# A change to a kernel

A Trainium2 kernel in raw Bass. Each change is traced through the code before it is run; then its result is given, and at the end why.

## The inputs

From the reference program:

~~~python
D_MODEL = 1024
BATCH = 1
SEQ = 1024
DEPTH = 1
N_HEADS_ATTN = 8
N_KV_HEADS = 2
GQA_GROUP = N_HEADS_ATTN // N_KV_HEADS
HEAD_DIM = 64
D_ATTN = N_HEADS_ATTN * HEAD_DIM
D_KV = N_KV_HEADS * HEAD_DIM
N_CONV_GROUPS = 8
D_CONV = D_MODEL - D_ATTN
CONV_WIDTH = 3
CMP_BLOCK = 32
CMP_STRIDE = 16
CMP_HIDDEN = 2 * HEAD_DIM
SEL_BLOCK = 64
SEL_TOPK = 16
WINDOW = 512
Q_CHUNK = 64
D_FF = 2816
FFN_CONV_WIDTH = 3
EPS = 1e-6
NEG = -1e30
BIG = 1e30
PROJ_WIDTHS = [D_ATTN] + [D_KV] * 6 + [3 * N_HEADS_ATTN] + [D_CONV] * 3
W_IN_COLS = sum(PROJ_WIDTHS)
kernel_name = "hymba_nsa_shortconv_convffn"
_drawn_inputs = setup_inputs
def setup_inputs(seed: int = 0) -> dict:
    key = jax.random.key(seed)
    ks = jax.random.split(key, 24)
    nrm = lambda k, shape, s: jax.random.normal(k, shape, jnp.float32) * s
    gain = lambda k, shape: 1.0 + 0.02 * jax.random.normal(k, shape, jnp.float32)
    L = DEPTH
    return {
        "x": nrm(ks[0], (BATCH, SEQ, D_MODEL), 1.0),
        "norm_mix_g": gain(ks[1], (L, D_MODEL)),
        "w_in": nrm(ks[2], (L, D_MODEL, W_IN_COLS), D_MODEL ** -0.5),
        "pos_ck": nrm(ks[3], (L, CMP_BLOCK, HEAD_DIM), 0.1),
        "w_ck1": nrm(ks[4], (L, CMP_BLOCK * HEAD_DIM, CMP_HIDDEN), (CMP_BLOCK * HEAD_DIM) ** -0.5),
        "w_ck2": nrm(ks[5], (L, CMP_HIDDEN, HEAD_DIM), CMP_HIDDEN ** -0.5),
        "pos_cv": nrm(ks[6], (L, CMP_BLOCK, HEAD_DIM), 0.1),
        "w_cv1": nrm(ks[7], (L, CMP_BLOCK * HEAD_DIM, CMP_HIDDEN), (CMP_BLOCK * HEAD_DIM) ** -0.5),
        "w_cv2": nrm(ks[8], (L, CMP_HIDDEN, HEAD_DIM), CMP_HIDDEN ** -0.5),
        "conv_mix_w": nrm(ks[9], (L, CONV_WIDTH, D_CONV), CONV_WIDTH ** -0.5),
        "norm_out_attn_g": gain(ks[10], (L, D_ATTN)),
        "norm_out_conv_g": gain(ks[11], (L, D_CONV)),
        "w_out": nrm(ks[12], (L, D_ATTN + D_CONV, D_MODEL), (D_ATTN + D_CONV) ** -0.5),
        "norm_ffn_g": gain(ks[13], (L, D_MODEL)),
        "w_gate": nrm(ks[14], (L, D_MODEL, D_FF), D_MODEL ** -0.5),
        "w_up": nrm(ks[15], (L, D_MODEL, D_FF), D_MODEL ** -0.5),
        "ffn_conv_w": nrm(ks[16], (L, FFN_CONV_WIDTH, D_FF), FFN_CONV_WIDTH ** -0.5),
        "ffn_conv_b": nrm(ks[17], (L, D_FF), 0.01),
        "w_down": nrm(ks[18], (L, D_FF, D_MODEL), D_FF ** -0.5),
        "norm_final_g": gain(ks[19], (D_MODEL,)),
    }
def setup_inputs(seed=0):
    import zlib
    import numpy as np
    out = dict(_drawn_inputs(seed))
    spreads = {}
    factors = {'pos_ck': 8.0,
     'norm_out_attn_g': 14.555,
     'norm_out_conv_g': 14.884,
     'norm_ffn_g': 4.824,
     'ffn_conv_b': 28.11,
     'norm_final_g': 8.034}
    for name, (base, spread) in spreads.items():
        noise = np.random.default_rng([zlib.crc32(name.encode()), seed]).standard_normal(out[name].shape)
        drawn = base * np.exp(spread * noise) if base else spread * noise
        out[name] = __import__('jax').numpy.asarray(drawn.astype(out[name].dtype))
    for name, factor in factors.items():
        out[name] = (out[name] * factor).astype(out[name].dtype)
    return out
~~~

## The kernel

This version passes the check below. Parts that the changes do not touch are left out, as marked.

~~~python
import numpy as np
import concourse.bass as bass
from concourse import mybir
from contextlib import ExitStack
F32 = mybir.dt.float32
F32R = mybir.dt.float32r
BF16 = mybir.dt.bfloat16
ALU = mybir.AluOpType
ACT = mybir.ActivationFunctionType
AX = mybir.AxisListType
P = 128
D = 1024
T = 1024
KT = D // P
TT = T // P
BANK = 512
HALVES = T // BANK
HEADS, KV, DH = 8, 2, 64
GROUP = HEADS // KV
DFF = 2816
FT = DFF // P
CMP_BLOCK, CMP_STRIDE = 32, 16
# ... lines 23 to 29 left out
EPS = 1e-6
# ... lines 31 to 39 left out
PAIRS = FT // 2
# ... lines 41 to 44 left out
P_GMIX, P_GOUT, P_GFFN, P_GFIN = 0, 8, 16, 24
# ... lines 46 to 57 left out
class Steps:
    def __init__(self, eng, sem):
        self.eng, self.sem, self.base, self.local, self.stack = eng, sem, 0, 0, []
    def add(self, ins):
# ... lines 62 to 73 left out
SEL, CMP, WIN = 0, 1, 2
# ... lines 75 to 101 left out
T_RING, T_BANK, O_BANK = 3, 4, 7
# ... lines 103 to 118 left out
FILL_PARTS, FILL_W = 4, T // 4
# ... lines 120 to 158 left out
def hybrid_layer(nc, xT, w_units, w_cmp1, w_cmp2, params_d, consts_d, masks_d, alibi_q, alibi_k, outT):
    with ExitStack() as ctx:
# ... lines 161 to 188 left out
        small = sb("small", [P, 56])
# ... lines 190 to 208 left out
        PS = ctx.enter_context(nc.psum_tensor("PS", [P, 8, BANK], F32))
        def par(c, n=1):
            return params[:, c:c + n] if isinstance(c, int) else params[:, bass.ds(c, n)]
# ... lines 212 to 221 left out
        KCMP, KSEL, KWIN, KEYS = 0, CW, CW + T, CW + 2 * T
# ... lines 223 to 315 left out
        x1_in, out_done = sem("x1_in"), sem("out_done")
# ... lines 317 to 320 left out
        ss_ready, ss_read, rt_ready, inv_rms_ready, rb_ready = (sem("ss_ready"), sem("ss_read"), sem("rt_ready"),
                                                             sem("inv_rms_ready"), sem("rb_ready"))
# ... lines 323 to 359 left out
        down_done, down_added = sem("down_done"), sem("down_added")
        x2sq_ready, acc2_ready, out_ready = sem("x2sq_ready"), sem("acc2_ready"), sem("out_ready")
        def at(base, coef, i, k):
            return (base + k) % RING, (base + k) // RING + (coef // RING) * i + 1, base + k + coef * i
        def norm_sums(acc, column=0, whole=True, bank=6):
# ... lines 365 to 378 left out
        def norm_dve(dve, steps, m, width, parts=1, bank=6):
# ... lines 380 to 386 left out
            nc.vector.tensor_scalar(small[:, 0:8], sums, 1.0 / width, EPS, ALU.mult, ALU.add).then_inc(ss_read, 1)
            dve.wait_ge(rt_ready, m + 1 + (m > 1))
            newton(steps).then_inc(inv_rms_ready, 1)
        def newton(steps, at=slice(0, 8)):
            v, root, r, rr, vrr, f, out = (small[:, c:c + 8][:, at] for c in (0, 8, 16, 32, 40, 48, 24))
            for ins in (lambda: nc.vector.reciprocal(r, root),
                        lambda: nc.vector.tensor_tensor(rr, r, r, ALU.mult),
                        lambda: nc.vector.tensor_tensor(vrr, rr, v, ALU.mult),
                        lambda: nc.vector.tensor_scalar(f, vrr, -0.5, 1.5, ALU.mult, ALU.add)):
                steps.add(ins())
                steps.settle()
            return nc.vector.tensor_tensor(out, f, r, ALU.mult)
# ... lines 399 to 402 left out
        def load(sp, base, coef, i, k):
            slot, held, n = at(base, coef, i, k)
            sp.wait_ge(unit_lo, n - RING + 1)
            src = w_units[n] if isinstance(n, int) else w_units[bass.ds(n, 1), :, :].rearrange("o p n -> (o p) n")
            cols = unit_cols(n)
            sp.dma_start(raw[:, slot, cols], src[:, cols]).then_inc(unit_in[slot], 16)
        def split_hi(act, base, coef, i, k, free=False):
# ... lines 410 to 413 left out
            cols = unit_cols(n)
            nc.scalar.activation(wh[:, slot, cols], raw[:, slot, cols], ACT.Copy).then_inc(unit_hi, 1)
        def split_lo(dve, base, coef, i, k, free=False):
# ... lines 417 to 420 left out
            cols = unit_cols(n)
            nc.vector.tensor_tensor(wl[:, slot, cols], raw[:, slot, cols], f32(wh[:, slot, cols]), ALU.subtract)\
                .then_inc(unit_lo, 1)
        def unit_tile(slot, p, hi, lo, kt, first, end):
            w_h, w_l = wh[:, slot, kt * P:(kt + 1) * P], wl[:, slot, kt * P:(kt + 1) * P]
            for h in range(HALVES):
                out, cols = PS[:, 2 * p + h, :], slice(h * BANK, (h + 1) * BANK)
                nc.tensor.matmul(out, w_h, hi(kt)[:, cols], start=first, stop=False)
                nc.tensor.matmul(out, w_h, lo(kt)[:, cols], start=False, stop=False)
            for h in range(HALVES):
                out, cols = PS[:, 2 * p + h, :], slice(h * BANK, (h + 1) * BANK)
# ... lines 432 to 450 left out
        ACC = F1[:, 4, :]
        SQ = [F1[:, 13, :], F1[:, 14, :]]
        LEFT, RIGHT = slice(0, BANK), slice(BANK, 2 * BANK)
        def half_of(h):
            return slice(h * BANK, (h + 1) * BANK)
        PRODUCTS = (("A11", "B11"), ("S2", "T2"), ("S1", "T1"), ("S3", "T3"), ("A12", "B21"), ("A22", "T4"), ("S4", "B22"))
        PRODUCT_BANK = (0, 1, 2, 1, 0, 3, 2)
        NP = len(PRODUCTS)
# ... lines 459 to 466 left out
        def operand(name, k, part):
# ... lines 468 to 476 left out
            return n(k + 4 * (name[1] == "2"))[:, RIGHT if name[2] == "2" else LEFT]
        def block_of(m, name):
            if name[0] == "S":
                return F1[:, X1 + 4 + int(name[1]) - 1, RIGHT]
# ... lines 481 to 483 left out
            return F1[:, X1 + 4 + b, LEFT] if m % 2 else raw[:, b // 2, half_of(b % 2)]
        def product_slot(w, n):
            s = (n + FIRST_SLOT) % SLOTS
            return w[:, s // 2, half_of(s % 2)]
        U3, U2 = raw[:, 2, LEFT], raw[:, 2, RIGHT]
        def folded(p, part):
            return 2 + 4 * (p - 1) + part
        DOWN = (("A11", "B11"), ("S1", "T1"), ("S2", "T2"), ("S4", "B22"), ("S3", "T3"), ("A12", "B21"), ("A22", "T4"))
        STEPS_DOWN = NP * PAIRS
        TAIL_K = 4
        HALF_D = KT // 2
        D1, D3 = F1[:, 4, LEFT], F1[:, 4, RIGHT]
        D2, D4 = PBm[:, 1024:1024 + BANK], PBm[:, 1024 + BANK:2048]
        def down_weight(w, v):
            return product_slot(w, NP * MATRICES + v)
        def down_raw(v):
            return raw[:, v % 4 // 2, half_of(v % 2)]
        def a_raw(n):
            return F1[:, X1 + 6 + n % 4 // 2, half_of(n % 2)]
        def a_part(n, part):
            s = n % 24
            return (R2[:, s, :] if s < 8 else R1[:, s - 8, :])[:, half_of(part)]
# ... lines 506 to 512 stand in the diff
        def final_add(n):
            return ADDS_OF_U2 + n + 1
        def square_slot(n):
            return SQ[n // 2 % 2][:, half_of(n % 2)]
        def acc2_count(n):
            h, k = divmod(n, KT)
            return sum(KT - 1 - s for s in TAIL_SUMS[:h]) + max(0, min(k, KT - 1 - TAIL_SUMS[h]))
        act_dram = nc.dram_tensor("gated", (NP, PAIRS, P, BANK), F32).ap()
        s_dram = nc.dram_tensor("weight_sums", (PAIRS, P, 4 * BANK), F32).ap()
# ... lines 522 to 528 left out
        def a_free(eng, n):
            if n < 8:
                eng.wait_ge(p_done, NP * (MATRICES - 1) + 3)
            elif n < 24:
# ... lines 533 to 535 left out
        def split_in_step(v):
            if v == 0:
                return [2, 3]
            if v == STEPS_DOWN - 5:
# ... lines 540 to 543 left out
        def _(sp):
# ... lines 545 to 567 left out
            for f in range(FILLS + 1):
                e, quarter = divmod(f, FILL_PARTS)
# ... lines 570 to 572 left out
                if f < FILLS:
                    if f > 1:
                        sp.wait_ge(fill_out, 16 * (f - 1))
                    sp.dma_start(fill_x[:, f % 2, :], xT[FILLED + e][:, fill_cols(quarter)]).then_inc(x_in[f % 2], 16)
                if f:
                    e, quarter = divmod(f - 1, FILL_PARTS)
                    sp.wait_ge(t_used, F_OF[f - 1] + 1)
                    sp.dma_start(part_dram[e][:, fill_cols(quarter)], fill_x[:, (f - 1) % 2, :]).then_inc(fill_out, 16)
# ... lines 581 to 595 left out
            def load_blocks(m, row):
                src = w_units[PAIR0 + 2 * m + row]
                if m == 1:
                    sp.dma_start(fill_blocks[:, 2 * row:2 * row + 2, :], src.rearrange("p (a b) -> p a b", a=2)).then_inc(blocks_in[1], 16)
# ... lines 600 to 602 left out
                else:
                    sp.dma_start(raw[:, row, :], src).then_inc(blocks_in[0], 16)
            def store_a(p, e, count):
                done = a_last if p == PAIRS - 1 else a_out
                sp.wait_ge(a_ready, count)
                if e:
                    sp.dma_start(act_dram[3][p], SA[1][:, LEFT]).then_inc(done, 16)
                    sp.dma_start(act_dram[5][p], SA[1][:, RIGHT]).then_inc(done, 16)
                else:
                    sp.dma_start(act_dram[0][p], SA[0][:, RIGHT]).then_inc(done, 16)
# ... lines 613 to 626 left out
            def load_down(v):
# ... lines 628 to 633 left out
                if name[0] == "S":
                    src = s_dram[k][:, (int(name[1]) - 1) * BANK:int(name[1]) * BANK]
                else:
                    src = w_units[DOWN0 + 2 * k + (name[2] == "2")][:, RIGHT if name[1] == "2" else LEFT]
                sp.dma_start(down_raw(v), src).then_inc(down_in[v % 4], 16)
            def load_a(n):
# ... lines 640 to 644 left out
                if n == 0:
                    sp.wait_ge(a_out, 48 * (PAIRS - 1))
                if n == PAIRS - 1:
                    sp.wait_ge(a_last, 48)
                if n == PAIRS:
                    sp.wait_ge(dt_out, 32 * (PAIRS - 1))
                if n == 2 * PAIRS - 1:
                    sp.wait_ge(dt_last, 32)
                sp.dma_start(a_raw(n), act_dram[q][k]).then_inc(a_in[n % 4], 16)
            sp.wait_ge(ws_out[0], 16 * ((PAIRS + 1) // 2))
            sp.wait_ge(ws_out[1], 16 * (PAIRS // 2))
# ... lines 656 to 659 left out
            for e in (1, 0):
                store_a(PAIRS - 1, e, folded(PAIRS - 1, 4 - e))
            for v in range(4, STEPS_DOWN):
                load_down(v)
                load_a(v)
                if 6 <= v < 6 + KT:
                    if v == 6:
                        sp.wait_ge(p_done, NP * MATRICES)
                        sp.wait_ge(a_last, 48)
                        sp.wait_ge(dt_made, 4 * PAIRS)
                    sp.dma_start(x2(v - 6), x1_dram[v - 6]).then_inc(x1_back, 16)
# ... lines 671 to 680 stand in the diff
            nc.gpsimd.memset(F1[:, ACCY, :], 0.0).then_inc(acc_clear, 1)
            pool.dma_start(masks[:, :], masks_d).then_inc(masks_in, 16)
            def load_weights(p):
                at = 4 * (p % 2)
                pool.dma_start(W2[:, at:at + 2, :], w_units[DOWN0 + 2 * p:DOWN0 + 2 * p + 2].rearrange("u p n -> p u n"))\
                    .then_inc(ws_in[p % 2], 16)
            def weight_sums(p):
                at = 4 * (p % 2)
                a11, a21, a12, a22 = (W2[:, at + n, cols] for n in (0, 1) for cols in (LEFT, RIGHT))
                s1, s2, s3, s4 = (W2[:, at + n, cols] for n in (2, 3) for cols in (LEFT, RIGHT))
# ... lines 691 to 693 left out
                nc.gpsimd.tensor_tensor(s1, a21, a22, ALU.add).then_inc(ws_made, 1)
# ... lines 695 to 701 left out
                if p + 2 < PAIRS:
# ... lines 703 to 708 left out
            for i in range(CONV_T):
                pool.wait_ge(conv_ready, i + 1)
                nc.gpsimd.tensor_tensor(F1[:, CT_S, :], F1[:, CT_S, :], F1[:, R_S, :], ALU.mult).then_inc(tapr_ready, 1)
# ... lines 712 to 714 left out
            pool.wait_ge(rb_ready, 2)
            for kv, c in ((0, P_POSK), (1, P_POSV)):
                nc.gpsimd.tensor_copy(RUNS[kv][:, :, :, CW], par(c, LEAD).rearrange("p (r o) -> p r o", o=1).broadcast_to([P, LEAD, KV])).then_inc(pos_in, 1)
                nc.gpsimd.tensor_copy(RUNS[kv][:, :, :, CW + 1:], par(c + LEAD, LEAD).rearrange("p (r o q) -> p r o q", o=1, q=1)
                                       .broadcast_to([P, LEAD, KV, 3])).then_inc(pos_in, 1)
            def query_tiles(g, half, h):
                tiles = slice(half * TT // 2, (half + 1) * TT // 2)
                return F1[0:DH, Q0 + 2 * g + h // 2, :].rearrange("p (i q) -> p i q", q=P)[:, tiles, :]
            def queries_again(g, half, h):
                src = query_tiles(g, half, h)
                nc.gpsimd.tensor_scalar(QB[half][0:DH, :, h, :], src, DH ** -0.5, None, ALU.mult).then_inc(qb_even, 1)
            def queries(g, half, h):
                src = query_tiles(g, half, h)
                if g:
                    pool.wait_ge(sc_ready, FREE_Q[1 + half])
                nc.gpsimd.tensor_scalar(QA[half][0:DH, :, h, :], src, DH ** -0.5, None, ALU.mult).then_inc(qp_hi, 1)
# ... lines 731 to 752 left out
            def gate_weights(n, which, h, count):
                g, i, _ = BLOCKS[n]
                part = lambda ap: ap.rearrange("p (b h) -> p b h", b=3)[:, which, h:h + count]
# ... lines 756 to 768 left out
            def weigh_compressed(n):
# ... lines 770 to 774 left out
                nc.gpsimd.tensor_tensor(e, e, weights(n, CMP, 0, GROUP).rearrange("p (h o) -> p h o", o=1)
                                        .broadcast_to([P, GROUP, CW]), ALU.mult).then_inc(ec_ready, 1)
# ... lines 777 to 784 left out
            nc.gpsimd.memset(ACC, 0.0).then_inc(acc_clear, 1)
# ... lines 786 to 798 left out
            def spread_silu(n, e):
                pool.wait_ge(silu_ready, n)
                nc.gpsimd.tensor_tensor(SA[e], SA[e], RB, ALU.mult).then_inc(sr_ready, 1)
            def sum_of(m, j):
# ... lines 803 to 810 left out
                if j == 1:
                    nc.gpsimd.tensor_tensor(a("S1"), a("A21"), a("A22"), ALU.add).then_inc(s_made, 1)
# ... lines 813 to 820 left out
            def act_sums(p):
# ... lines 822 to 824 left out
                nc.gpsimd.tensor_tensor(D1, SA[0][:, LEFT], SA[0][:, RIGHT], ALU.subtract).then_inc(dt_made, 1)
                nc.gpsimd.tensor_tensor(D3, SA[1][:, LEFT], SA[0][:, LEFT], ALU.subtract).then_inc(dt_made, 1)
                pool.wait_ge(dt_made, 4 * p + 1)
                nc.gpsimd.tensor_tensor(D2, SA[1][:, LEFT], D1, ALU.subtract).then_inc(dt_made, 1)
                pool.wait_ge(dt_made, 4 * p + 3)
                nc.gpsimd.tensor_tensor(D4, SA[1][:, RIGHT], D2, ALU.subtract).then_inc(dt_made, 1)
                pool.wait_ge(dt_made, 4 * p + 4)
                done = dt_last if p == PAIRS - 1 else dt_out
# ... lines 833 to 845 left out
                if m + 2 < MATRICES:
                    for j in range(1, 5):
                        sum_of(m + 2, j)
                spread_silu(m + 3, 1)
                spread_silu(m + 4, 0)
            act_sums(PAIRS - 1)
# ... lines 852 to 858 stand in the diff
                        nc.gpsimd.tensor_tensor(acc, square_slot(n - 1), square_slot(n), ALU.add).then_inc(acc2_ready, 1)
# ... lines 860 to 865 stand in the diff
                act.wait_ge(x_in[k], 16)
                nc.scalar.activation(h_hi(k), F1[:, k, :], ACT.Copy, scale=par(P_GMIX + k)).then_inc(g_hi, 1)
            def plain_square(k):
                if k > 2:
                    act.wait_ge(acc_ready, k - 2)
                dst = F1[:, 10, :] if k == 0 else F1[:, 8 + k % 2, :]
                nc.scalar.activation(dst, F1[:, k, :], ACT.Square).then_inc(sq_ready, 1)
# ... lines 873 to 882 left out
            act.wait_ge(rb_ready, 1)
            nc.scalar.activation(F1[:, R_S, :], pair(3), ACT.Copy).then_inc(r_ready, 1)
            nc.scalar.activation(F1[:, R2_S, :], pair(3), ACT.Square).then_inc(r_ready, 1)
            with act.Fori(0, CONV_T) as i:
                split_hi(act, 3, 3, i, 0)
                act.wait_ge(cu_ready, i + 1)
                nc.scalar.activation(F1[:, CT_S, :], F1[:, CU_S, :], ACT.Copy, scale=par(P_CONV + 3 * i + 2))\
# ... lines 890 to 892 left out
                nc.scalar.activation(F1[:, SQ_S, :], F1[:, bass.ds(Y0 + i, 1), :].rearrange("p o t -> p (o t)"),
                                     ACT.Square).then_inc(ysq_ready, 1)
# ... lines 895 to 897 left out
            act.wait_ge(ws_out[0], 16 * ((PAIRS + 1) // 2))
            act.wait_ge(ws_out[1], 16 * (PAIRS // 2))
# ... lines 900 to 921 left out
            def keys(g, half, part):
                rows, cols = slice(half * DH, (half + 1) * DH), slice(part * BANK, (part + 1) * BANK)
                nc.scalar.activation(KA[g][rows, KSEL + half * T:KSEL + (half + 1) * T][:, cols], F1[rows, K0 + 2 * g, cols],
                                     ACT.Copy).then_inc(k_hi, 1)
            def queries(g, half, h):
                tiles, rows = slice(half * TT // 2, (half + 1) * TT // 2), slice((h % 2) * DH, (h % 2 + 1) * DH)
                if g:
                    act.wait_ge(sc_ready, FREE_Q[1 + half])
                src = F1[rows, Q0 + 2 * g + h // 2, :].rearrange("p (i q) -> p i q", q=P)[:, tiles, :]
                nc.scalar.activation(QA[half][rows, :, h, :], src, ACT.Copy, scale=DH ** -0.5).then_inc(q_hi, 1)
                if h % 2:
                    nc.scalar.activation(QB[half][0:DH, :, h, :], src, ACT.Copy, scale=DH ** -0.5).then_inc(qb_odd, 1)
# ... lines 934 to 940 left out
            def values_hi(piece):
                act.wait_ge(vt_ready, 1)
                turned = pair(2).rearrange("p (j b d) -> p b j d", b=2, d=DH)
                for dst, b, tiles in VALUE_PIECES[piece]:
                    nc.scalar.activation(dst[:, :, 0:DH], turned[:, b, tiles, :], ACT.Copy).then_inc(v_hi, 1)
# ... lines 946 to 988 left out
            def split_step(s):
                n, br, j = STEPS[s]
                cols = turned_cols(br)
# ... lines 992 to 1049 left out
            def next_hi(d):
                nc.scalar.activation(n_hi(d), F1[:, X1 + d, :], ACT.Copy, scale=par(P_GFFN + d)).then_inc(n_hi_ready, 1)
            def residual_square(d):
# ... lines 1053 to 1055 left out
                nc.scalar.activation(SQ[0], F1[:, X1 + d, :], ACT.Square).then_inc(x1sq_ready, 1)
            def scaled(k):
                nc.scalar.activation(F1[:, X1 + k, :], F1[:, X1 + k, :], ACT.Copy, scale=par(P_GFFN + k)).then_inc(xg_ready, 1)
# ... lines 1059 to 1094 left out
            act.wait_ge(rb_ready, 3)
# ... lines 1096 to 1142 left out
            def a_split(n):
                act.wait_ge(a_in[n % 4], 16 * (n // 4 + 1))
                a_free(act, n)
                nc.scalar.activation(a_part(n, 0), a_raw(n), ACT.Copy).then_inc(da_hi, 1)
# ... lines 1147 to 1163 left out
            def squares(steps):
                for n in steps:
                    h, k = divmod(n, KT)
                    act.wait_ge(down_added, final_add(n))
                    if n > 3:
                        act.wait_ge(acc2_ready, acc2_count(max(n - 4, KT * ((n - 4) // KT) + 1)))
# ... lines 1170 to 1176 stand in the diff
                for n in split_in_step(v):
                    down_split(n)
                    a_split(n)
                if q == 4 and 4 <= k < 8:
                    squares([k - 4])
                if q == 5 and 1 <= k < 5:
                    squares([k + 3])
                if q == 6 and 1 <= k < 5:
# ... lines 1185 to 1192 stand in the diff
            def plain_lo(k):
                dve.wait_ge(g_hi, k + 1)
                nc.vector.scalar_tensor_tensor(h_lo(k), F1[:, k, :], par(P_GMIX + k), f32(h_hi(k)), ALU.mult, ALU.subtract)\
                    .then_inc(g_lo, 1)
            def plain_sum(k):
                dve.wait_ge(sq_ready, k + 1)
                if k > 1:
                    dve.wait_ge(acc_ready, k - 1)
                nc.vector.tensor_tensor(F1[:, 10, :], F1[:, 10, :], F1[:, 8 + k % 2, :], ALU.add).then_inc(acc_ready, 1)
            dve.wait_ge(params_in, 16)
            for k in range(KT):
# ... lines 1204 to 1206 left out
                elif k > RING:
# ... lines 1208 to 1211 left out
            norm_dve(dve, steps, 0, D)
            def evac(base, coef, i, k, slot):
                _, _, n = at(base, coef, i, k)
                dve.wait_ge(unit_done, n + 1)
                nc.vector.tensor_tensor(slot, pair((base + k) % 3), F1[:, R_S, :], ALU.mult).then_inc(qkv_ready, 1)
            dve.wait_ge(r_ready, 2)
            dve.wait_ge(acc_clear, 1)
            with dve.Fori(0, CONV_T) as i:
                steps.enter(i, CONV_T, 1)
# ... lines 1221 to 1223 left out
                nc.vector.tensor_tensor(F1[:, U_S, :], pair(0), F1[:, R2_S, :], ALU.mult).then_inc(u_ready, 1)
                dve.wait_ge(u_ready, i + 1)
                dve.wait_ge(unit_done, 3 * i + 2)
                nc.vector.tensor_tensor(cu, pair(1), F1[:, U_S, :], ALU.mult).then_inc(cu_ready, 1)
# ... lines 1228 to 1238 left out
                nc.vector.tensor_tensor(y, pair(2), tap, ALU.mult).then_inc(y_ready, 1)
                dve.wait_ge(ysq_ready, i + 1)
                nc.vector.tensor_tensor(F1[:, ACCY, :], F1[:, ACCY, :], F1[:, SQ_S, :], ALU.add).then_inc(accy_ready, 1)
# ... lines 1242 to 1246 left out
            dve.wait_ge(rb_ready, 2)
            for k in range(CONV_T):
                nc.vector.scalar_tensor_tensor(F1[:, Y0 + k, :], F1[:, Y0 + k, :], par(P_GOUT + 4 + k), pair(3),
                                               ALU.mult, ALU.mult).then_inc(yn_ready, 1)
# ... lines 1251 to 1265 left out
            def position_bias(kv):
# ... lines 1267 to 1269 left out
                nc.vector.tensor_tensor(hidc[:, kv, :, :], hidc[:, kv, :, :], HIDDEN[kv][:, 0], ALU.add).then_inc(posb_ready, 1)
            def gate_lo():
                slot, _, n = at(GATE_UNIT, 0, 0, 0)
                part = lambda ap, half: ap.rearrange("p (k c) -> p k c", c=P)[:, :, half * 3 * HEADS:(half + 1) * 3 * HEADS]
# ... lines 1274 to 1311 left out
            def keys(g, half, part):
                rows, other = slice(half * DH, (half + 1) * DH), slice((1 - half) * DH, (2 - half) * DH)
                cols = slice(KSEL + half * T + part * BANK, KSEL + half * T + (part + 1) * BANK)
# ... lines 1315 to 1318 left out
            def queries(g, half, h):
                tiles, e = slice(half * TT // 2, (half + 1) * TT // 2), h % 2
# ... lines 1321 to 1374 left out
            def over_compressed(n):
                _, i, _ = BLOCKS[n]
                cols = slice(CMP * GROUP, (CMP + 1) * GROUP)
# ... lines 1378 to 1387 left out
            def split_step(s):
                n, br, j = STEPS[s]
                cols = turned_cols(br)
# ... lines 1391 to 1458 left out
            def residual(d):
                split_lo(dve, OUT0 + d + 2, 0, 0, 0)
                dve.wait_ge(unit_done, OUT0 + d + 1)
                x1 = F1[:, X1 + d, :]
# ... lines 1463 to 1494 left out
            def taps(n, f, e, count):
# ... lines 1496 to 1501 left out
                nc.vector.scalar_tensor_tensor(T1[e][:, 2:], gate[:, 0:T - 2], par(P_FCW + 3 * f), T1[e][:, 2:],
                                               ALU.mult, ALU.add).then_inc(taps_ready, 1)
            def first_gate(e):
                dve.wait_ge(unit_done, FFN0 + 2 * e + 1)
                nc.vector.tensor_tensor(GR[e], pair(2 * e), RB, ALU.mult).then_inc(gr_ready, 1)
            def first_up(e):
                dve.wait_ge(unit_done, FFN0 + 2 * e + 2)
                dve.wait_ge(sr_ready, e + 1)
                nc.vector.tensor_tensor(SA[e], SA[e], pair(2 * e + 1), ALU.mult).then_inc(a_ready, 1)
# ... lines 1511 to 1526 left out
            def sum_u2(m):
                dve.wait_ge(p_done, NP * m + 2)
                dve.wait_ge(s1_made, m + 1)
                nc.vector.tensor_tensor(U2, PS[:, 4 * (m % 2) + 1, :], U3, ALU.add).then_inc(u2_made, 1)
            def sum_u3(m):
                dve.wait_ge(p_done, NP * m + 4)
                dve.wait_ge(u2_made, m + 1)
                nc.vector.tensor_tensor(U3, PS[:, 4 * (m % 2) + 1, :], U3, ALU.add).then_inc(u3_made, 1)
            def sum_c(m, quarter):
                e, at = quarter
                out = GR[e][:, at]
                if quarter == C22:
                    dve.wait_ge(u3_made, m + 1)
                    ins = nc.vector.tensor_tensor(out, PS[:, 4 * (m % 2) + 2, :], U3, ALU.add)
                elif quarter == C21:
                    dve.wait_ge(p_done, NP * m + 6)
                    ins = nc.vector.tensor_tensor(out, U3, PS[:, 4 * (m % 2) + 3, :], ALU.subtract)
                else:
                    dve.wait_ge(p_done, NP * m + 7)
                    ins = nc.vector.tensor_tensor(out, PS[:, 4 * (m % 2) + 2, :], U2, ALU.add)
                ins.then_inc(c_made, 1)
            def fold(m, quarter):
# ... lines 1549 to 1553 left out
                else:
                    dve.wait_ge(c_made, 3 * m + (C22, C21, C12).index(quarter) + 1)
                    made = GR[e][:, at]
                if m % 2 == 0:
                    nc.vector.tensor_tensor(GR[e][:, at], made, RB[:, at], ALU.mult).then_inc(gr_ready, 1)
                else:
                    dve.wait_ge(sr_ready, 2 * p + 2 - e)
                    nc.vector.tensor_tensor(SA[e][:, at], SA[e][:, at], made, ALU.mult).then_inc(a_ready, 1)
# ... lines 1562 to 1565 left out
            def a_split(n):
                dve.wait_ge(da_hi, n + 1)
                nc.vector.tensor_tensor(a_part(n, 1), a_raw(n), f32(a_part(n, 0)), ALU.subtract).then_inc(da_lo, 1)
# ... lines 1569 to 1599 left out
                            a_split(q // 2 - 2)
            sum_c(MATRICES - 1, C12)
            dve.wait_ge(c_made, 3 * MATRICES)
            fold(MATRICES - 1, C12)
            def add_down(bank, d, cols, before=0):
                if before:
# ... lines 1606 to 1621 stand in the diff
                for n in split_in_step(v):
                    down_split(n)
                    a_split(n)
                if v == PAIRS:
                    dve.wait_ge(x1_back, 16 * KT)
                if q and k == 0:
                    dve.wait_ge(dw_done, q * PAIRS)
                if q == 1 and k < 4:
                    add_down(k, k, RIGHT)
                if q == 2 and k < 8:
                    add_down(4 + k % 4, k, LEFT)
                if q == 3 and k < 4:
                    add_down(k, k, LEFT, before=ADDS_OF_P1 + k + 1)
                if q == 4 and k < 4:
                    add_down(4 + k, k, LEFT, before=ADDS_OF_P5 + k + 1)
                if q == 5 and k < 4:
                    add_down(k, 4 + k, LEFT, before=ADDS_OF_P1 + 4 + k + 1)
# ... lines 1639 to 1657 stand in the diff
                pe.wait_ge(unit_lo, n + 1)
                pe.wait_ge(g_lo, kt + 1)
                last = unit_tile(n, n, h_hi, h_lo, kt, kt == 0, kt == KT - 1)
                if kt == KT - 1:
                    last.then_inc(unit_done, 1)
            for n, kt in ((0, 0), (0, 1), (1, 0), (1, 1), (0, 2), (1, 2), (2, 0), (2, 1), (2, 2)):
# ... lines 1664 to 1685 left out
            def compressed_hidden(kv):
                pe.wait_ge(hc_lo, OF_SOURCE[kv])
                for l in range(CMP_BLOCK // 2):
                    late = l >= LEAD
                    s_both = source[:, :, :].rearrange("p a (r g m) -> p a r g m", g=KV, m=CMP_RUN)[:, :, l % LEAD, :, late:late + HW]
                    w_h, w_l, end = w1_hi[:, l, :], w1_lo[:, kv, l, :], l == CMP_BLOCK // 2 - 1
# ... lines 1692 to 1694 left out
            def gate_matmuls(n):
                pe.wait_ge(unit_lo, n + 1)
                for kt in range(KT):
                    w = wh[:, n % RING, kt * P:(kt + 1) * P]
                    for h in range(HALVES):
                        out, cols = PS[:, 2 * (n % 3) + h, :], half_of(h)
# ... lines 1701 to 1744 left out
            def scores(U):
# ... lines 1746 to 1766 left out
                def part(bank, col, key, count, masked):
# ... lines 1768 to 1860 left out
            def fill(f):
                e, quarter = divmod(f, FILL_PARTS)
# ... lines 1863 to 1868 left out
                out, cols = PS[:, T_BANK + at % T_RING, 0:FILL_W], slice(quarter * FILL_W, (quarter + 1) * FILL_W)
                for k in range(4):
                    w_h, w_l = (w[:, e % 2, k * P:(k + 1) * P] for w in (fill_hi, fill_lo))
# ... lines 1872 to 1928 left out
            def product(m, q):
# ... lines 1930 to 1937 left out
                elif q == 0:
                    pe.wait_ge(left, folded(m // 2, 2))
                elif q == 1:
                    pe.wait_ge(u3_made, m - 1)
                elif q == 2:
                    pe.wait_ge(c_made, 3 * (m - 1))
                elif q == 5:
# ... lines 1945 to 1947 left out
                elif q == 4:
                    pe.wait_ge(s1_made, m + 1)
                elif q == 6:
# ... lines 1951 to 1955 left out
                fresh = bank not in PRODUCT_BANK[:q]
                for k in range(4):
                    w_h, w_l = (product_slot(w, n)[:, k * P:(k + 1) * P] for w in (wh, wl))
                    nc.tensor.matmul(out, w_h, operand(name, k, 0), start=fresh and k == 0, stop=False, skip_group_check=not fresh)
                    nc.tensor.matmul(out, w_h, operand(name, k, 1), start=False, stop=False, skip_group_check=not fresh)
                    last = nc.tensor.matmul(out, w_l, operand(name, k, 0), start=False, stop=k == 3, skip_group_check=not fresh)
                last.then_inc(p_done, 1)
# ... lines 1963 to 1975 stand in the diff
                    pe.wait_ge(u3_made, MATRICES - 1)
                    pe.wait_ge(c_made, 3 * (MATRICES - 1))
                elif q == 1:
                    pe.wait_ge(a_ready, folded(PAIRS - 1, 2))
                    pe.wait_ge(u3_made, MATRICES)
                    pe.wait_ge(c_made, 3 * MATRICES)
# ... lines 1982 to 2004 stand in the diff
            for v in range(STEPS_DOWN - TAIL_K):
                if v % PAIRS == 0:
                    banks_free(v // PAIRS)
                pe.wait_ge(dw_lo, v + 1)
                pe.wait_ge(da_lo, v + 1)
                for d in range(HALF_D):
                    last = down_tile(v, d)
                last.then_inc(dw_done, 1)
                if v == SUMS_AT:
                    tail_sums(0)
                if v == SPREAD_AT:
# ... lines 2016 to 2027 stand in the diff
    q, kc, vc, ks, vs, kw, vw, gl, bg, cg, u = _OFF[:-1]
    out = []
    for j in range(CONV_T):
        out += [range(o + j * P, o + (j + 1) * P) for o in (u, cg, bg)]
    out += [range(q + j * P, q + (j + 1) * P) for j in range(4)]
# ... lines 2033 to 2072 left out
    both = np.zeros((KV, KV, AR, CW + 2 * T), np.float32)
    for g in range(KV):
        both[g, g] = ak
    return consts, m, aq.reshape(KV * AR, GROUP * T), both.reshape(KV, KV * AR, CW + 2 * T)
def kernel(x, norm_mix_g, w_in, pos_ck, w_ck1, w_ck2, pos_cv, w_cv1, w_cv2, conv_mix_w, norm_out_attn_g,
# ... lines 2078 to 2091 left out
    cols = lambda a, n: np.asarray(a).reshape(n, P).T
# ... lines 2093 to 2107 left out
    args.append(nc.dram_tensor("outT", (KT, P, T), F32, kind="ExternalOutput").ap())
# ... lines 2109 to 2111 left out
~~~

## The check

Each version is built for the chip and then run in the instruction-level simulator with its race detector on. The run must end, and the outputs must be finite and agree with the reference within bounds. A version can fail by a data race, a semaphore race, a deadlock, NaN or inf, wrong values, a read of memory that it has not written, or a refusal by the build. The simulator fills memory that was never written with NaN and refuses most reads of bytes that still belong to an earlier tile.

## Change 1, to the kernel above

~~~diff
--- before.py
+++ after.py
@@ -506,7 +506,21 @@
         def x2(k):
             return F1[:, X1 + k if k < 4 else k - 4, :]
         TAIL_SUMS = (0, 1)
-        SUMS_BANK, SPREAD_BANK = (4, 6), (5, 7)
+        SUMS_BANK, SPREAD_BANK = (4, 6, 4), (5, 7, 5)
+        QUARTERS, QUARTER = 2, BANK // 2
+        TAIL_PARTS = 1 + QUARTERS
+        def quarter(c):
+            return slice(c * QUARTER, (c + 1) * QUARTER)
+        def tail_cols(part):
+            return slice(BANK + (part - 1) * QUARTER, BANK + part * QUARTER) if part else LEFT
+        def tail_tiles(part):
+            return slice(4 + 2 * (part - 1), 4 + 2 * part) if part else slice(0, 4)
+        def quarter_square(c, d):
+            return KT + HALF_D + HALF_D * c + d
+        def quarter_add(c, d):
+            return ADDS_OF_P2 + HALF_D * c + d + 1
+        def quarter_acc(c, d):
+            return KT - 1 + HALF_D - 1 + (HALF_D - 1) * c + d + 1
         LAST_Q = PAIRS * (NP - 1)
         SUMS_AT, NORM_AT, SPREAD_AT, SCALE_AT = LAST_Q + 1, LAST_Q + 2, LAST_Q + 4, LAST_Q + 5
         ADDS_OF_P1, ADDS_OF_P5, ADDS_OF_U2, ADDS_OF_P3, ADDS_OF_U3, ADDS_OF_P2 = 4, 12, 16, 20, 24, 28
@@ -671,10 +685,11 @@
             for k in range(KT):
                 sp.wait_ge(out_ready, k + 1)
                 sp.dma_start(outT[k][:, LEFT], x2(k)[:, LEFT]).then_inc(out_done, 16)
-            for k in range(KT):
-                sp.wait_ge(out_ready, KT + k + 1)
-                sp.dma_start(outT[k][:, RIGHT], x2(k)[:, RIGHT]).then_inc(out_done, 16)
-            sp.wait_ge(out_done, 16 * HALVES * KT)
+            for part in range(1, TAIL_PARTS):
+                for k in range(KT):
+                    sp.wait_ge(out_ready, KT * part + k + 1)
+                    sp.dma_start(outT[k][:, tail_cols(part)], x2(k)[:, tail_cols(part)]).then_inc(out_done, 16)
+            sp.wait_ge(out_done, 16 * TAIL_PARTS * KT)
         @block.gpsimd
         def _(pool):
             pool.wait_ge(ss_ready, 1)
@@ -852,7 +867,7 @@
             pool.wait_ge(dt_last, 32)
             for h in range(HALVES):
                 acc = ACC[:, half_of(h)]
-                for k in range(1, KT - TAIL_SUMS[h]):
+                for k in range(1, HALF_D if h else KT):
                     n = KT * h + k
                     pool.wait_ge(x2sq_ready, n + 1)
                     if k == 1:
@@ -860,6 +875,13 @@
                     else:
                         pool.wait_ge(acc2_ready, acc2_count(n - 1))
                         nc.gpsimd.tensor_tensor(acc, acc, square_slot(n), ALU.add).then_inc(acc2_ready, 1)
+            for c in range(QUARTERS):
+                acc = ACC[:, tail_cols(1 + c)]
+                for d in range(HALF_D - 1):
+                    n = quarter_square(c, d)
+                    pool.wait_ge(x2sq_ready, n + 1)
+                    pool.wait_ge(acc2_ready, quarter_acc(c, d) - 1)
+                    nc.gpsimd.tensor_tensor(acc, acc, square_slot(n)[:, 0:QUARTER], ALU.add).then_inc(acc2_ready, 1)
         @block.scalar
         def _(act):
             def plain_hi(k):
@@ -1170,7 +1192,7 @@
                     nc.scalar.activation(square_slot(n), x2(k)[:, half_of(h)], ACT.Square).then_inc(x2sq_ready, 1)
             def tail_root(h):
                 act.wait_ge(ss_read, 5 + h)
-                at = slice(4 * h, 4 * h + 4)
+                at = tail_tiles(h)
                 nc.scalar.activation(small[:, 8:16][:, at], small[:, 0:8][:, at], ACT.Sqrt).then_inc(rt_ready, 1)
             for v in range(STEPS_DOWN):
                 q, k = divmod(v, PAIRS)
@@ -1185,8 +1207,23 @@
                     squares([KT + k - 1])
                 if v == NORM_AT:
                     tail_root(0)
-            squares(range(KT + HALF_D, 2 * KT))
+            def squares_of_quarter(c, tiles):
+                for d in tiles:
+                    n = quarter_square(c, d)
+                    act.wait_ge(down_added, quarter_add(c, d))
+                    if c and d == HALF_D - 1:
+                        act.wait_ge(ss_ready, 5)
+                    elif c:
+                        act.wait_ge(acc2_ready, quarter_acc(0, d))
+                    else:
+                        act.wait_ge(acc2_ready, acc2_count(max(n - 4, KT + 1)))
+                    nc.scalar.activation(square_slot(n)[:, 0:QUARTER], x2(HALF_D + d)[:, tail_cols(1 + c)], ACT.Square)\
+                        .then_inc(x2sq_ready, 1)
+            squares_of_quarter(0, range(HALF_D))
+            squares_of_quarter(1, range(2))
             tail_root(1)
+            squares_of_quarter(1, range(2, HALF_D))
+            tail_root(2)
         @block.vector
         def _(dve):
             steps = Steps(dve, dve_step)
@@ -1606,16 +1643,18 @@
                     dve.wait_ge(down_added, before)
                 x1 = x2(d)[:, cols]
                 nc.vector.tensor_tensor(x1, PS[:, bank, :], x1, ALU.add).then_inc(down_added, 1)
+            def tail_mean(h):
+                at = tail_tiles(h)
+                dve.wait_ge(ss_ready, 4 + h)
+                nc.vector.tensor_scalar(small[:, 0:8][:, at], PS[:, SUMS_BANK[h], 0:at.stop - at.start], 1.0 / D, EPS,
+                                        ALU.mult, ALU.add).then_inc(ss_read, 1)
             def tail_norm(h):
-                at = slice(4 * h, 4 * h + 4)
-                dve.wait_ge(ss_ready, 4 + h)
-                nc.vector.tensor_scalar(small[:, 0:8][:, at], PS[:, SUMS_BANK[h], 0:4], 1.0 / D, EPS, ALU.mult, ALU.add)\
-                    .then_inc(ss_read, 1)
                 dve.wait_ge(rt_ready, 5 + h)
-                newton(steps, at).then_inc(inv_rms_ready, 1)
+                newton(steps, tail_tiles(h)).then_inc(inv_rms_ready, 1)
             def tail_scale(h, k):
-                x1 = x2(k)[:, half_of(h)]
-                nc.vector.scalar_tensor_tensor(x1, x1, par(P_GFIN + k), PS[:, SPREAD_BANK[h], :], ALU.mult, ALU.mult)\
+                x1, cols = x2(k)[:, tail_cols(h)], tail_cols(h)
+                nc.vector.scalar_tensor_tensor(x1, x1, par(P_GFIN + k), PS[:, SPREAD_BANK[h], 0:cols.stop - cols.start],
+                                               ALU.mult, ALU.mult)\
                     .then_inc(out_ready, 1)
             for v in range(STEPS_DOWN):
                 q, k = divmod(v, PAIRS)
@@ -1639,19 +1678,36 @@
                 if q == 6 and k < 4:
                     add_down(4 + k, k, RIGHT, before=k + 1)
                 if v == NORM_AT:
+                    tail_mean(0)
                     tail_norm(0)
                 if v == SCALE_AT:
                     dve.wait_ge(rb_ready, 4)
                 if SCALE_AT <= v < SCALE_AT + 4:
                     tail_scale(0, 2 * (v - SCALE_AT))
                     tail_scale(0, 2 * (v - SCALE_AT) + 1)
+            def add_quarter(c, d):
+                dve.wait_ge(down_done, HALF_D * c + d + 1)
+                x1 = x2(HALF_D + d)[:, tail_cols(1 + c)]
+                nc.vector.tensor_tensor(x1, PS[:, d, quarter(c)], x1, ALU.add).then_inc(down_added, 1)
             for d in range(HALF_D):
-                dve.wait_ge(down_done, d + 1)
-                add_down(d, HALF_D + d, RIGHT)
+                add_quarter(0, d)
+            add_quarter(1, 0)
+            add_quarter(1, 1)
+            tail_mean(1)
+            add_quarter(1, 2)
             tail_norm(1)
+            add_quarter(1, 3)
             dve.wait_ge(rb_ready, 5)
+            for k in range(3):
+                tail_scale(1, k)
+            tail_mean(2)
+            tail_scale(1, 3)
+            tail_norm(2)
+            for k in range(4, KT):
+                tail_scale(1, k)
+            dve.wait_ge(rb_ready, 6)
             for k in range(KT):
-                tail_scale(1, k)
+                tail_scale(2, k)
         @block.tensor
         def _(pe):
             def plain_unit(n, kt):
@@ -1963,13 +2019,14 @@
             for m in range(MATRICES):
                 for q in range(NP):
                     product(m, q)
-            def down_tile(v, d):
+            def down_tile(v, d, cols=slice(0, BANK)):
                 q, k = divmod(v, PAIRS)
                 w_h, w_l = (down_weight(w, v)[:, d * P:(d + 1) * P] for w in (wh, wl))
-                out, fresh = PS[:, 4 * (q % 2) + d, :], q == 0 or q % 2 == 1
-                nc.tensor.matmul(out, w_h, a_part(v, 0), start=fresh and k == 0, stop=False, skip_group_check=not fresh)
-                nc.tensor.matmul(out, w_h, a_part(v, 1), start=False, stop=False, skip_group_check=not fresh)
-                return nc.tensor.matmul(out, w_l, a_part(v, 0), start=False, stop=k == PAIRS - 1, skip_group_check=not fresh)
+                out, fresh = PS[:, 4 * (q % 2) + d, cols], q == 0 or q % 2 == 1
+                a_h, a_l = (a_part(v, part)[:, cols] for part in range(2))
+                nc.tensor.matmul(out, w_h, a_h, start=fresh and k == 0, stop=False, skip_group_check=not fresh)
+                nc.tensor.matmul(out, w_h, a_l, start=False, stop=False, skip_group_check=not fresh)
+                return nc.tensor.matmul(out, w_l, a_h, start=False, stop=k == PAIRS - 1, skip_group_check=not fresh)
             def banks_free(q):
                 if q == 0:
                     pe.wait_ge(gr_ready, folded(PAIRS - 1, 2))
@@ -1982,23 +2039,26 @@
                 else:
                     pe.wait_ge(down_added, (ADDS_OF_P1, ADDS_OF_P5, ADDS_OF_U2, ADDS_OF_P3, ADDS_OF_U3)[q - 2])
             def tail_sums(h):
-                last_square = KT * (h + 1) - 1
-                pe.wait_ge(acc2_ready, acc2_count(last_square))
+                tiles = tail_tiles(h).stop - tail_tiles(h).start
+                pe.wait_ge(acc2_ready, quarter_acc(h - 1, HALF_D - 2) if h else acc2_count(KT - 1))
                 pe.wait_ge(down_added, ADDS_OF_U3 + SUMS_BANK[h] - 4 + 1)
-                for part in range(1 + TAIL_SUMS[h]):
+                n = quarter_square(h - 1, HALF_D - 1)
+                for part in range(2 if h else 1):
                     if part:
-                        n = last_square - TAIL_SUMS[h] + part
                         pe.wait_ge(x2sq_ready, n + 1)
-                    for t in range(TT // HALVES):
-                        src = square_slot(n)[:, t * P:(t + 1) * P] if part else ACC[:, half_of(h)][:, t * P:(t + 1) * P]
+                    for t in range(tiles):
+                        src = (square_slot(n) if part else ACC[:, tail_cols(h)])[:, t * P:(t + 1) * P]
                         last = nc.tensor.matmul(PS[:, SUMS_BANK[h], t:t + 1], src, ones[:, 0:1], start=part == 0 and t == 0,
-                                                stop=part == TAIL_SUMS[h] and t == 3)
+                                                stop=part == (1 if h else 0) and t == tiles - 1)
                 last.then_inc(ss_ready, 1)
             def tail_spread(h):
+                at = tail_tiles(h)
                 pe.wait_ge(inv_rms_ready, 3 + h + 1)
                 pe.wait_ge(down_added, ADDS_OF_U3 + SPREAD_BANK[h] - 4 + 1)
-                for t in range(TT // HALVES):
-                    column = 24 + h * TT // HALVES + t
+                if h == 2:
+                    pe.wait_ge(out_ready, KT)
+                for t in range(at.stop - at.start):
+                    column = 24 + at.start + t
                     last = nc.tensor.transpose(PS[:, SPREAD_BANK[h], t * P:(t + 1) * P],
                                                small[:, column:column + 1].broadcast_to([P, P]), ident)
                 last.then_inc(rb_ready, 1)
@@ -2016,12 +2076,18 @@
                     tail_spread(0)
             pe.wait_ge(dw_lo, STEPS_DOWN)
             pe.wait_ge(da_lo, STEPS_DOWN)
-            for d in range(HALF_D):
-                for v in range(STEPS_DOWN - TAIL_K, STEPS_DOWN):
-                    last = down_tile(v, d)
-                last.then_inc(down_done, 1)
-            tail_sums(1)
+            for c in range(QUARTERS):
+                for d in range(HALF_D):
+                    if c:
+                        pe.wait_ge(down_added, quarter_add(0, d))
+                    for v in range(STEPS_DOWN - TAIL_K, STEPS_DOWN):
+                        last = down_tile(v, d, quarter(c))
+                    last.then_inc(down_done, 1)
+                    if c == 1 and d == 1:
+                        tail_sums(1)
             tail_spread(1)
+            tail_sums(2)
+            tail_spread(2)
 _W = [512] + [128] * 6 + [24] + [512] * 3
 _OFF = [int(v) for v in np.cumsum([0] + _W)]
 def _unit_columns():
~~~

### Trace

1. The hunks, in order.
   - Constants: `SUMS_BANK` becomes (4,6,4) and `SPREAD_BANK` (5,7,5). New names include `quarter`, `tail_cols`, `tail_tiles`, `quarter_square`, `quarter_add` and `quarter_acc`.
   - SP: RIGHT is stored as two 256-column parts on `out_ready`, and the `out_done` total grows.
   - Pool: the second half accumulates only k=1..3; two quarter loops follow on ACC, `x2sq_ready` and `acc2_ready`.
   - ACT: `tail_root` uses `tail_tiles`; squares go per quarter, with `tail_root(1)` between them and `tail_root(2)` last.
   - DVE: `tail_mean` is split from `tail_norm`; `add_quarter`, a third mean/norm and a third scale are added.
   - PE: `down_tile` takes columns; `tail_sums` and `tail_spread` run for h=0,1,2; banks 0-3 are finished quarter by quarter.

2. Indices. With KT=8, HALF_D=4 and BANK=512, QUARTER is 256. `tail_cols` gives 0:512, 512:768, 768:1024, and `tail_tiles` gives 0:4, 4:6, 6:8. `quarter_square(0,d)` is 12..15 and `quarter_square(1,d)` is 16..19. `quarter_add` is 29..32, then 33..36. `quarter_acc(0,d)` is 11..13 and `quarter_acc(1,d)` is 14..16. In `tail_sums(0)`, n is 11, but `range(2 if h else 1)` never uses it.

3. Pool counts. The first half makes 7 adds. The second makes k=1,2,3, so `acc2_ready` is 10. Quarter 0, d=0 waits `quarter_acc(0,0) - 1` = 10 and makes 11; d=2 makes 13. Quarter 1, d=0 waits 13, and d=2 makes 16. `acc2_count(n-1)` for n=10, 11 gives 8, 9, which matches. Tiles 0..3 reach all 512 right columns of ACC, and 4..6 are added per quarter. Tile 7 comes from its square slot in `tail_sums`, so all eight tiles are summed once.

4. Are square slots overwritten early? There are four, chosen by n modulo 4.
   - n=12 and 13 replace 8 and 9; `acc2_count(max(n - 4, KT + 1))` is `acc2_count(9)`=8, the add that reads both.
   - n=14 waits 9 and n=15 waits 10, the readers of squares 10 and 11.
   - n=16, 17, 18 wait 11, 12, 13, the readers of 12, 13, 14.
   - n=19 replaces 15, which PE reads. `act.wait_ge(ss_ready, 5)` is the guard. `tail_mean(h)` waits `ss_ready` 4+h, so value 5 is `tail_sums(1)` complete. That wait closes the slot question.

5. Adds. Before the tail, `down_added` is 28. `add_quarter(0,0..3)` makes 29..32 and quarter 1 makes 33..36, so each square waits for its own add. Only the final add touches x2(4..7) RIGHT: the visible q=1 and q=6 adds take RIGHT of x2(0..3) and the others LEFT. No unfenced DVE read-after-write appears.

6. PE against DVE in banks 0-3. The Trainium skill's PSUM page states that two engines on one bank and quadrant collide even at different columns. PE c=0 writes bank d; DVE reads it after `down_done` d+1, when PE has moved to bank d+1. For c=1, `pe.wait_ge(down_added, quarter_add(0, d))` precedes the first write into bank d: 29 for bank 0, 30 for bank 1, 32 for bank 3. The second read waits `down_done` 4+d+1. No pair overlaps.

7. Does the column split upset accumulation? Tail steps are v=73..76, q=6, k=7..10. There `fresh` is false, so `start` is False and nothing clears the bank's bits. Matmuls up to v=72 covered all 512 columns; each quarter then gets its four steps once, with stop at k=10. Columns 0:256 are finished when read. Operands `a_part(v, part)[:,cols]` and the output both have 256 columns. Weights and a-parts are used twice, and nothing printed reloads them after the last step. The sums come out right.

8. Sums banks. `tail_sums(1)` writes bank 6 after `down_added` 27 (the q=6 add of bank 6) and `acc2_ready` 13, and its part 1 also after `x2sq_ready` 16. Only part 0, t=0 starts, clearing the bits of the bank; t=1 overwrites, and part 1 accumulates onto both. `tail_sums(2)` reuses bank 4. Its earlier reader is `tail_mean(0)`; PE already passed `inv_rms_ready` 4 in `tail_spread(0)`, which follows that read through `ss_read` and `rt_ready`. It waits `acc2_ready` 16 and `x2sq_ready` 20. ACC columns 512:768 take no writes after count 13, so PE's read of them is safe.

9. Spread banks. `tail_spread(1)` writes two 128-column transposes into bank 7, from columns 28 and 29. `tail_spread(2)` writes bank 5 from columns 30 and 31. Could `tail_scale(0, ...)` still be reading bank 5? `pe.wait_ge(out_ready, KT)` covers all eight reads. Meanwhile DVE scales from bank 7, a different bank. `inv_rms_ready` 5 and 6 and `rb_ready` 5 and 6 line up with the producers.

10. Norm counts. Tail h=0 has `ss_ready` 4, `ss_read` 5, `rt_ready` 5; h=1 and h=2 advance each by one. `tail_norm(1)` reads `small` columns 4:6, which DVE itself wrote. `rt_ready` 6 comes through ACT's `ss_read` 6 wait, so the write has finished. Newton's temporaries settle after each step, and calls for different h use disjoint columns.

11. Is there a cycle?
   - PE runs tiles (0,0..3), (1,0), (1,1), `tail_sums(1)`, (1,2), (1,3), spread 1, sums 2, spread 2.
   - DVE runs adds (0,0..3), (1,0), (1,1), mean 1 (`ss_ready` 5), add (1,2), norm 1 (`rt_ready` 6), add (1,3).
   - ACT does squares 12..17, then root 1 (`ss_read` 6). Squares 16 and 17 need adds 33, 34 and `acc2_ready` 11, 12, all ahead of mean 1. `tail_sums(1)` needs only squares up to 15.
   - Root 1 frees norm 1, then spread 1, so `rb_ready` 5. Squares 18, 19 need adds 35, 36, which do not depend on root 2.
   - Sums 2 needs square 19, which needs `ss_ready` 5, already met. Mean 2 then leads to root 2, norm 2 and spread 2. Every wait points backwards.

12. In-place scaling. `tail_scale(1,k)` overwrites columns 512:768; ACT's squares of them finished before `x2sq_ready` 16, which `tail_sums(1)` awaited ahead of `rb_ready` 5. ACT may still read columns 768:1024, which are disjoint. `tail_scale(2,k)` follows `rb_ready` 6, hence `x2sq_ready` 20 and all adds. SP stores part 1 at `out_ready` 9..16 and part 2 at 17..24. `out_done` waits 16·3·8=384, the full total of 24 stores, which shows that all of them have landed.

13. Operands and names. Each DVE add or scale has one PSUM input; Pool touches SBUF only; ACT squares SBUF. `quarter` is a local in SP and in `fill`, and a parameter of `sum_c` and `fold`, but SP calls only `tail_cols`, which uses `QUARTER`. DVE and PE lines left out could rebind the name in the block's scope; the printed ones do not.

14. Weighing: no fault was found in counts, banks, slots or order. The riskiest new access is PE's c=1 write into a bank whose other quarter DVE has just read, closed by `pe.wait_ge(down_added, quarter_add(0, d))`. Next is reuse of bank 5, closed by `out_ready` 8. The residual doubt is the left-out lines. A pass is expected.

Verdict before the run: it passes the check (chance of passing: 91 in 100).

### Result

The version passed the check. It also gave the right result on a Trainium2 chip.

## Why change 1 passed

A near version failed with a data race:

~~~text
PsumBankConflict: PSUM bank conflict (core 0): PE WRITE(PS) and the earlier DVE READ(PS) both use PSUM bank 0, partitions 0-31, and nothing orders them: the earlier instruction is DVE instruction #1266 and engine PE is only synchronized with DVE instructions through #1259.
Prior Instruction I-6722 : DVE TensorTensor wait:S[down_done]>=1 out=[dt.float32@F1_set+512:[[15360, 128], [1, 256]]] in=[dt.float32@PS_set:[[4096, 128], [1, 256]], dt.float32@F1_set+512:[[15360, 128], [1, 256]]] op=AluOpType.add  update:S[down_added]++1
[cut]
~~~

From that version to this one:

~~~diff
--- before.py
+++ after.py
@@ -2079,4 +2079,6 @@
             for c in range(QUARTERS):
                 for d in range(HALF_D):
+                    if c:
+                        pe.wait_ge(down_added, quarter_add(0, d))
                     for v in range(STEPS_DOWN - TAIL_K, STEPS_DOWN):
                         last = down_tile(v, d, quarter(c))
~~~

The change makes PE visit banks 0-3 twice in the tail: `down_tile(v, d, quarter(c))` fills 256 columns of bank `d`, then returns to that bank with c=1, while DVE's `add_quarter(0, d)` reads the first quarter once `down_done` reaches d+1. The two touch different columns, but the skill page on PSUM states that two engines on the same bank and quadrant at once collide even at different columns. Before the change, PE did not come back to these banks after the final add, so no such order was needed.

`pe.wait_ge(down_added, quarter_add(0, d))` supplies it: 29, 30, 31, 32 for banks 0 to 3, each the count that DVE's read of that bank posts.

The near version lacks only the two lines `if c:` and that wait. Its message names the DVE add as I-6722: it waits `down_done` >= 1, reads 256 columns of PS from bank 0 and increments `down_added`. The part of the message printed here does not identify the PE write by id; it is likely the first c=1 matmul into bank 0. PE was synchronized with DVE only through #1259, while the read is #1266. The added wait closes exactly that gap, and the version also gave the right result on a chip.

The trace in hindsight. The forecast was right. Step 6 decided it: it applied the bank rule despite disjoint columns and named `pe.wait_ge(down_added, quarter_add(0, d))`, the line the near version lacks. One phrase there is false: "when PE has moved to bank d+1". For d=3, PE goes to bank 0, the first c=1 tile, not bank 4. The finding stands, as that tile waits for 29. The other counts recompute: slots, 11..16 for `acc2_ready`, 29..36 for `down_added`, 384 for `out_done`. Step 13 left open whether unseen lines rebind `quarter`, and step 14 kept a doubt about left-out lines; the pass settles these for this version.

To carry over. When a change splits a matmul's columns so that PE returns to a PSUM bank another engine is draining, check for a wait on that engine's read before the second write; disjoint columns of one bank and quadrant do not make it safe.
